# A change to a kernel

A Trainium2 kernel in Tile. Each change is traced through the code before it is run; then its result is given, and at the end why.

## The inputs

From the reference program:

~~~python
D_MODEL = 1024
BATCH = 1
SEQ = 256
DEPTH = 2
GRID_W = 64
CTX_LEN = 256
D_CONV = D_MODEL // 4
CONV_K = 3
D_GMLP = D_MODEL // 4
GMLP_GROUPS = 4
GMLP_CHUNK = 128
HEAD_DIM = 64
N_HEADS = D_MODEL // 128
N_KV_HEADS = N_HEADS // 4
Q_PER_KV = N_HEADS // N_KV_HEADS
WINDOW = 128
ATT_BLOCK = 128
ROPE_BASE = 10000.0
N_BRANCH = 3
D_FF_DENSE = ((8 * D_MODEL // 3) + 255) // 256 * 256
N_EXPERTS = 8
TOP_K = 2
D_FF_EXPERT = 7 * D_MODEL // 2
N_DENSE = (DEPTH + 1) // 2
N_MOE = DEPTH // 2
EPS = 1e-6
NEG_INF = -1e30
OFF_CONV = 0
OFF_GMLP = OFF_CONV + 3 * D_CONV
OFF_Q = OFF_GMLP + 2 * D_GMLP
OFF_K = OFF_Q + N_HEADS * HEAD_DIM
OFF_V = OFF_K + N_KV_HEADS * HEAD_DIM
OFF_GATE = OFF_V + N_KV_HEADS * HEAD_DIM
D_IN = OFF_GATE + N_BRANCH * D_MODEL
KV_W = N_KV_HEADS * HEAD_DIM
kernel_name = "hybrid_parallel_conv_gmlp_swa_moe_dit"
_drawn_inputs = setup_inputs
def setup_inputs(seed: int = 0) -> dict:
    key = jax.random.key(seed)
    ks = jax.random.split(key, 24)
    f32 = jnp.float32
    def nrm(k, shape, scale):
        return jax.random.normal(k, shape, f32) * scale
    D = D_MODEL
    return {
        "x": nrm(ks[0], (BATCH, SEQ, D), 1.0),
        "c": nrm(ks[1], (BATCH, D), 1.0),
        "ctx": nrm(ks[2], (BATCH, CTX_LEN, D), 1.0),
        "c_ctx": nrm(ks[3], (D,), 1.0),
        "w_mod": nrm(ks[4], (DEPTH, D, 6 * D), 0.5 * D ** -0.5),
        "b_mod": nrm(ks[5], (DEPTH, 6 * D), 0.01),
        "norm1_g": 1.0 + nrm(ks[6], (DEPTH, D), 0.05),
        "norm2_g": 1.0 + nrm(ks[7], (DEPTH, D), 0.05),
        "w_in": nrm(ks[8], (DEPTH, D, D_IN), D ** -0.5),
        "conv_w": nrm(ks[9], (DEPTH, CONV_K, D_CONV), CONV_K ** -0.5),
        "gmlp_ws": nrm(ks[10], (DEPTH, GMLP_GROUPS, GMLP_CHUNK, GMLP_CHUNK), GMLP_CHUNK ** -0.5),
        "gmlp_b": 1.0 + nrm(ks[11], (DEPTH, GMLP_GROUPS, GMLP_CHUNK), 0.05),
        "attn_sink": nrm(ks[12], (DEPTH, N_HEADS), 0.5),
        "w_br_conv": nrm(ks[13], (DEPTH, D_CONV, D), D_CONV ** -0.5),
        "w_br_gmlp": nrm(ks[14], (DEPTH, D_GMLP, D), D_GMLP ** -0.5),
        "w_br_attn": nrm(ks[15], (DEPTH, N_HEADS * HEAD_DIM, D), (N_HEADS * HEAD_DIM) ** -0.5),
        "w_out": nrm(ks[16], (DEPTH, D, D), D ** -0.5),
        "ffn_w_gu": nrm(ks[17], (N_DENSE, D, 2 * D_FF_DENSE), D ** -0.5),
        "ffn_w_d": nrm(ks[18], (N_DENSE, D_FF_DENSE, D), D_FF_DENSE ** -0.5),
        "moe_router": nrm(ks[19], (N_MOE, D, N_EXPERTS), D ** -0.5),
        "moe_w_gu": nrm(ks[20], (N_MOE, N_EXPERTS, D, 2 * D_FF_EXPERT), D ** -0.5),
        "moe_w_d": nrm(ks[21], (N_MOE, N_EXPERTS, D_FF_EXPERT, D), D_FF_EXPERT ** -0.5),
        "final_norm_g": 1.0 + nrm(ks[22], (D,), 0.05),
    }
def setup_inputs(seed=0):
    import zlib
    import numpy as np
    out = dict(_drawn_inputs(seed))
    spreads = {}
    factors = {'ctx': 11.53, 'gmlp_b': 4.459, 'attn_sink': 50.546}
    for name, (base, spread) in spreads.items():
        noise = np.random.default_rng([zlib.crc32(name.encode()), seed]).standard_normal(out[name].shape)
        drawn = base * np.exp(spread * noise) if base else spread * noise
        out[name] = __import__('jax').numpy.asarray(drawn.astype(out[name].dtype))
    for name, factor in factors.items():
        out[name] = (out[name] * factor).astype(out[name].dtype)
    return out
~~~

## The kernel

This version passes the check below. Parts that the changes do not touch are left out, as marked.

~~~python
import math
from contextlib import ExitStack
import numpy as np
import concourse.bass as bass
import concourse.tile as tile
from concourse import mybir
from concourse._compat import with_exitstack
F32 = mybir.dt.float32
F32R = mybir.dt.float32r
BF16 = mybir.dt.bfloat16
I32 = mybir.dt.int32
U32 = mybir.dt.uint32
AF = mybir.ActivationFunctionType
OP = mybir.AluOpType
D = 1024
KD = 8
NT = 512
NX = 256
# ... lines 19 to 22 left out
NE = 8
FE = 3584
NS = FE // 512
SLOTS = 192
# ... lines 27 to 42 left out
class Chunk:
    def __init__(self, ap, cols, pool=16):
        self.ap, self.cols, self.pool = ap, cols, pool
        self.raw = self.hi = self.lo = None
class Stream:
    def __init__(self, nc, chunks):
        self.nc, self.chunks = nc, chunks
# ... lines 50 to 52 left out
        self.held = []
# ... lines 54 to 58 left out
    def dma(self):
        while self.n_dma < len(self.chunks) and self.raw_slots:
            c = self.chunks[self.n_dma]
# ... lines 62 to 65 left out
    def conv_high(self):
        c = self.ready = self.chunks[self.n_conv]
        pool, th, _ = self.pair_slots[0]
        c.hi = pool.tile([128, 2048], F32R, name=th)
        self.nc.scalar.copy(c.hi[:, :c.cols], c.raw[:, :c.cols])
    def conv(self, upto):
        while self.n_conv < min(upto, len(self.chunks)) and self.pair_slots:
            c = self.chunks[self.n_conv]
            pool, th, tl = c.pair = self.pair_slots.pop(0)
            n = c.cols
            if self.ready is not c:
                c.hi = pool.tile([128, 2048], F32R, name=th)
            c.lo = pool.tile([128, 2048], F32R, name=tl)
            if self.ready is c:
                self.ready = None
            else:
                self.nc.scalar.copy(c.hi[:, :n], c.raw[:, :n])
            m = n * (16 - c.pool) // 16
            for eng, a, b in ((self.nc.vector, 0, m), (self.nc.gpsimd, m, n)):
                if a < b:
                    eng.tensor_tensor(c.lo[:, a:b], c.raw[:, a:b], c.hi[:, a:b].bitcast(F32), op=OP.subtract)
            self.raw_slots.append(c.slot)
            self.n_conv += 1
            self.dma()
    def take(self, n=1):
        self.pair_slots += [c.pair for c in self.held]
        self.conv(self.n_take + n)
        got = self.chunks[self.n_take:self.n_take + n]
        self.held = list(got)
# ... lines 95 to 97 left out
    def free(self, c):
        self.held.remove(c)
        self.pair_slots.append(c.pair)
        self.conv(self.n_take + self.lead)
@with_exitstack
def backbone_kernel(ctx, tc, xT, small, const, moe_const, gmw, gmb, modk, modd, wa, wg2, wg4, wo, fgu, fd, mgu, mdn, fing, out):
    nc = tc.nc
    ctx.enter_context(tc.manual_schedule())
    glob = ctx.enter_context(tc.tile_pool(name="glob", bufs=1))
    layer_stack = ExitStack()
    body = layer_stack.enter_context(tc.tile_pool(name="body", bufs=1, side="right"))
    ps = layer_stack.enter_context(tc.tile_pool(name="ps", bufs=1, space=bass.MemoryType.PSUM))
    def psum(tag):
        bufs = {"mm": 3, "sc": 2, "tp": 2, "pv": 1}[tag]
        return ps.tile([128, 512], F32, name=tag, bufs=bufs)
    mm = nc.tensor.matmul
# ... lines 114 to 128 left out
    sv = {n: sml[:, a:b] for n, (a, b) in SM.items()}
    def mixer_chunks(l):
        p = 8 if l else 16
        res = [Chunk(wa[l, j], 2048, 0 if l == 0 and j == 1 else p) for j in range(5)]
        res += [Chunk(wa[l, 5], 2048, p)]
        res += [Chunk(wg2[l, 8 + j], 1280, p) for j in range(8)]
        res += [Chunk(wa[l, j], 2048, p) for j in range(6, 8)]
        res += [Chunk(wg2[l, j], 1280, p) for j in range(8)]
        res += [Chunk(wg4[l, j], 1536, p) for j in range(8)]
        return res + [Chunk(wo[l, j], 2048, 0) for j in range(4)]
    chunks = mixer_chunks(0)
    for hf in range(2):
# ... lines 141 to 151 stand in the diff
        if not mod_rows:
            mod_rows.append(rawp.tile([128, 2048], F32, name="mraw").rearrange("p (t k) -> p t k", t=2))
        while loads[0] < min(upto, 2 * len(mod_order)):
            l, j = mod_order[loads[0] // 2]
            t = loads[0] % 2
            nc.sync.dma_start(mod_rows[0][:, t], modd[l * 24 + j][:, t * 1024:(t + 1) * 1024])
            loads[0] += 1
    def columns(w, l, i, vs, bias=0.0):
        for v in vs:
            for h in range(2):
                o = (modv if h else mcol)[:, l, v, i:i + 1]
                nc.vector.tensor_tensor_reduce(scr(), w[:, h * 512:(h + 1) * 512], crows[:, v, h * 512:(h + 1) * 512],
                                               scale=1.0, scalar=mcol[:, l, v, i:i + 1] if h else bias,
                                               op0=OP.mult, op1=OP.add, accum_out=o)
    def mod_piece(n, t, v, last):
# ... lines 167 to 169 left out
        loads[1] += last
    mod_order = [(0, j) for j in range(8, 24)] + [(1, j) for j in range(24)]
    background = []
    for n, (l, j) in enumerate(mod_order):
        nv = 2 if l == 0 or j < 8 else 1
        background += [lambda n=n, t=t, v=v, last=v == nv - 1: mod_piece(n, t, v, last) for t in range(2) for v in range(nv)]
    done = [0]
    def bg(n):
        for _ in range(min(n, len(background))):
# ... lines 179 to 197 left out
    st = Stream(nc, chunks)
    rawp = ctx.enter_context(tc.tile_pool(name="rawp", bufs=1))
# ... lines 200 to 202 left out
    front = front_stack.enter_context(tc.tile_pool(name="front", bufs=1, side="right"))
    crow_stack = ExitStack()
    crows = crow_stack.enter_context(tc.tile_pool(name="crows", bufs=1, side="right")).tile([128, 2, D], F32, name="crows")
    def scr(dt=F32):
        return front.tile([128, 512], dt, name="scr", bufs=10)
    def tiny(n=8, dt=F32):
        return glob.tile([128, n], dt, name="tiny", bufs=24)
    def rsqrt(nv, n):
        y, t = tiny(), tiny()
        nc.vector.tensor_scalar(y[:, :n].bitcast(I32), nv.bitcast(I32), -0.5, MAGIC, op0=OP.mult, op1=OP.add)
        for _ in range(3):
# ... lines 214 to 221 left out
    mkp = mk_stack.enter_context(tc.tile_pool(name="mkp", bufs=1))
    mkt = []
    def load_mk(j):
        mkt.append(mkp.tile([128, 2048], F32, name="mk", bufs=5))
        nc.sync.dma_start(mkt[j], modk[j])
    def square(k, n, pool=KD - 2):
        s = scr()
        dst = sq_acc[:, :n] if k == 0 else s[:, :n]
        nc.scalar.activation(dst, x[:, k, :n], AF.Square)
# ... lines 231 to 233 left out
    def silu(dst, src, t):
        nc.scalar.activation(t, src, AF.Tanh, scale=0.5)
        nc.vector.scalar_tensor_tensor(t, t, 1.0, src, op0=OP.add, op1=OP.mult)
        nc.vector.tensor_scalar(dst, t, 0.5, None, op0=OP.mult)
# ... lines 238 to 249 left out
    for g in range(4):
        p = psum("mm" if g < 3 else "sc")
        for i in range(4):
            v, kk = divmod(4 * g + i, KD)
            mm(p[:, i * 128:(i + 1) * 128], cTv[:, kk, v:v + 1].to_broadcast([128, 128]), ident, start=True, stop=True)
        cp.append(p)
# ... lines 256 to 259 left out
    for g in range(4):
        nc.scalar.copy(crows.rearrange("p v k -> p (v k)")[:, g * 512:(g + 1) * 512], cp[g])
    def inv_rms(nt, then=None):
        ss = psum("pv")
        for i in range(nt):
            mm(ss[:, i:i + 1], sq_acc[:, i * 128:(i + 1) * 128], ones[:, 0:1], start=True, stop=True)
# ... lines 266 to 344 left out
    def prod(p, wh, wl, ah, al, ks, n, first=True, last=True):
# ... lines 346 to 352 left out
    def block2(c, nn, acts=None, ks=range(KD), p=None):
# ... lines 354 to 356 left out
        for k in ks:
            for i in range(2):
                prod(p[i], lambda k: h[:, k, i * 128:i * 128 + 128], lambda k: g[:, k, i * 128:i * 128 + 128], ah, al, [k], nn,
                     first=k == 0, last=k == KD - 1)
        return p
    def mixer(l, kv, extra=()):
# ... lines 363 to 367 left out
        mp = mix_stack.enter_context(tc.tile_pool(name=f"mix{l}", bufs=1))
        mix = mp.tile([128, KD, n], F32, name="mix")
        q = {}
        yh, yl = {}, {}
# ... lines 372 to 384 left out
        def block(c, col, width, nn, acts=None):
# ... lines 386 to 401 left out
        for j in range(2):
            c = st.take()
            for i in range(2):
# ... lines 405 to 408 left out
                if j == 0 and i == 0:
# ... lines 410 to 416 left out
                    pt = psum("tp")
# ... lines 418 to 424 left out
        def att_q(j):
# ... lines 426 to 429 left out
            src = q[t][:, s * NX:(s + 1) * NX]
# ... lines 431 to 449 left out
        def att_b(j):
# ... lines 451 to 453 left out
            mx, nm, den, es = tiny(), tiny(), tiny(), tiny()
            if s == 0:
                p = [scr(), scr()]
                for i in range(2):
                    nc.vector.tensor_tensor_reduce(p[i], u["s"][i], mask[:, i, :], scale=0.125, scalar=-1e30, op0=OP.add, op1=OP.max,
                                                   accum_out=mx[:, i:i + 1])
# ... lines 460 to 463 left out
            else:
# ... lines 465 to 469 left out
                for i in range(2):
                    nc.scalar.activation(p[:, i * NX:(i + 1) * NX], sc[:, i, :], AF.Exp, bias=nm[:, i:i + 1], scale=0.125,
                                         accum_out=den[:, i:i + 1])
# ... lines 473 to 479 left out
        def att_c(j):
# ... lines 481 to 484 left out
            for g in range(nk // 2):
                pt = psum("tp")
# ... lines 487 to 496 left out
        def att_d(j):
# ... lines 498 to 503 left out
            if t not in yh:
                yh[t] = mp.tile([128, n], F32R, name="q", bufs=5)
                yl[t] = mp.tile([128, n], F32R, name="yl", bufs=4)
# ... lines 507 to 527 left out
        for g in range(ns):
            pg = psum("mm")
            for i in range(2):
                o = pg[:, i * NX:(i + 1) * NX]
                ts = slice((2 * g + i) * 128, (2 * g + i + 1) * 128)
# ... lines 533 to 560 left out
        for i in range(2):
            p = block(c, i * 128, 128, n)
            cc.append(mp.tile([128, n], F32, name="cc", bufs=2))
# ... lines 564 to 582 left out
        def gate_pass(kb, ah, al, first, ticks):
            for d in range(KD):
# ... lines 585 to 590 left out
                tg = scr()
# ... lines 592 to 643 left out
        for j in range(4):
# ... lines 645 to 647 left out
            for i in range(2):
                p = pp[i] if pp else block(c, i * 128, 128, n, acts)
                d = 2 * j + i
                for s in range(ns):
                    xs = x[:, d, s * NX:(s + 1) * NX]
                    nc.vector.scalar_tensor_tensor(xs, p[:, s * NX:(s + 1) * NX], mcolumn(l, s, 2, d), xs, op0=OP.mult, op1=OP.add)
# ... lines 654 to 657 left out
    def gelu2(p, n):
        s, t = scr(), scr()
        nc.scalar.activation(s[:, :n], p[:, :n], AF.Square)
# ... lines 661 to 679 left out
    fp = ffn_stack.enter_context(tc.tile_pool(name="ffn", bufs=1))
    for hf in range(2):
        ah, al = {}, {}
        for f in range(11):
# ... lines 684 to 687 left out
            if hf == 0 and f == 0:
                for k in range(KD):
                    for i, p in enumerate((pg, pu)):
                        prod(p, lambda k: h[:, k, i * 128:i * 128 + 128], lambda k: g[:, k, i * 128:i * 128 + 128], fh, fl, [k], NT,
                             first=k == 0, last=k == KD - 1)
            else:
                for i, p in enumerate((pg, pu)):
# ... lines 695 to 701 left out
            ah[f] = fp.tile([128, NT], F32R, name="ah", bufs=12)
            al[f] = fp.tile([128, NT], F32R, name="al", bufs=12)
            nc.scalar.copy(ah[f], t)
            nc.vector.tensor_tensor(al[f], t, ah[f].bitcast(F32), op=OP.subtract)
# ... lines 706 to 710 left out
        for d in range(8):
# ... lines 712 to 715 left out
            for s in range(2):
                xs = x[:, d, s * NX:(s + 1) * NX]
                nc.vector.scalar_tensor_tensor(xs, p[:, s * NX:(s + 1) * NX], mcolumn(0, s, 5, d), xs, op0=OP.mult, op1=OP.add)
# ... lines 719 to 725 left out
    pre = ctx.enter_context(tc.tile_pool(name="pre", bufs=1))
    mst = pre.tile([128, 256], F32, name="mst")
    nc.sync.dma_start(mst, moe_const)
    ltri, slots = mst[:, 0:128], mst[:, 128:256]
# ... lines 730 to 743 left out
    norm(1, NT, 0, 1, after=step)
# ... lines 745 to 747 left out
    nc.vector.tensor_tensor(rts, rt, modv[:, 1, 0, 32:40, None].to_broadcast([128, KD, 8]), op=OP.mult)
    rows = []
    def spread(i, g):
        p = psum("mm")
        for k in range(4):
            mm(p[:, k * 128:(k + 1) * 128], mcolumn(1, 0, i, 4 * g + k).to_broadcast([128, 128]), ident, start=True, stop=True)
        o = len(rows)
        rows.append(x[:, 2 * o:2 * o + 2, NX:])
        nc.scalar.copy(rows[o], p.rearrange("p (a b) -> p a b", a=2))
    def router_shift():
        p = psum("mm")
        for k in range(KD):
            mm(p[:, 0:8], mcolumn(1, 0, 3, k).to_broadcast([128, 128]), rt[:, k, :], start=k == 0, stop=k == KD - 1)
        nc.scalar.copy(rtc, p[:, 0:8])
# ... lines 762 to 770 stand in the diff
    rank = mo.tile([128, 2, 8], F32, name="rank")
    rank_h = mo.tile([128, 2, 8], F32, name="rank_h")
    cnt = mo.tile([128, 25], I32, name="cnt")
    none = mo.tile([128, 8], BF16, name="none")
    before, every = [scr(BF16)[:, 0:128] for _ in range(2)]
    nc.gpsimd.memset(none, 0.0)
    nc.gpsimd.memset(every, 1.0)
    nc.gpsimd.tensor_copy(before, ltri)
    pl = [psum("sc"), psum("sc")]
    def router(k):
# ... lines 781 to 784 left out
    ss = psum("pv")
    for i in range(2):
        mm(ss[:, i:i + 1], sq_acc[:, i * 128:(i + 1) * 128], ones[:, 0:1], start=True, stop=True)
    for k in range(3, KD):
        router(k)
    v = tiny()
    nc.vector.tensor_scalar(v[:, :2], ss[:, :2], -0.5 / D, -0.5 * EPS, op0=OP.mult, op1=OP.add)
    r = rsqrt(v[:, :2], 2)
    tms = {}
    quarters = [(0, 0), (1, 0), (0, 1), (1, 1)]
    def token_turn(n):
        i, g = quarters[n]
        p = tms[i, g] = psum("mm" if n < 3 else "tp")
        for k in range(4):
            nc.tensor.transpose(p[:, k * 128:(k + 1) * 128], x[:, 4 * g + k, i * 128:(i + 1) * 128], ident)
# ... lines 800 to 814 stand in the diff
    v8, fi, fh, oh, w = [mo.tile([128, 2, 8], F32, name=nm) for nm in ("v8", "fi", "fh", "oh", "wt")]
    for i in range(2):
        nc.vector.scalar_tensor_tensor(lg[:, i, :], pl[i][:, 0:8], r[:, i:i + 1], rtc, op0=OP.mult, op1=OP.add)
    for i in range(2):
        nc.vector.max(v8[:, i, :], lg[:, i, :])
    for i in range(2):
        nc.vector.max_index(i8[:, i, :], v8[:, i, :], lg[:, i, :])
    nc.vector.tensor_copy(fi[:, :, 0:2], i8[:, :, 0:2])
    where = slots[:, None, 0:8].to_broadcast([128, 2, 8])
    first, second = (fi[:, :, n:n + 1].to_broadcast([128, 2, 8]) for n in range(2))
    nc.vector.tensor_tensor(fh, where, first, op=OP.is_equal)
    nc.vector.tensor_tensor(oh, where, second, op=OP.is_equal)
# ... lines 827 to 837 left out
    nc.vector.tensor_scalar(rank, sel, -4096.0, 4096.0, op0=OP.mult, op1=OP.add)
    count, full = tiny(), tiny()
    nc.vector.tensor_tensor(rank, rank, prk[:, 0:16].rearrange("p (i e) -> p i e", i=2), op=OP.add)
    nc.vector.tensor_copy(count, prk[:, 16:24])
    nc.vector.tensor_scalar(full, prk[:, 16:24], 64.0, None, op0=OP.is_gt)
    nc.vector.scalar_tensor_tensor(rank_h, full[:, None, :].to_broadcast([128, 2, 8]), -128.0, rank, op0=OP.mult, op1=OP.add)
    token_scale(2)
    token_scale(3)
    g2r = mo.tile([128, D], F32, name="g2r")
    for g in range(2):
        p = psum("sc")
        for k in range(4):
            mm(p[:, k * 128:(k + 1) * 128], mcolumn(1, 0, 5, 4 * g + k).to_broadcast([128, 128]), ident, start=True, stop=True)
        nc.scalar.copy(g2r[:, g * 512:(g + 1) * 512], p)
    front_stack.close()
    layer_stack.close()
    mp = ctx.enter_context(tc.tile_pool(name="moe2", bufs=1, side="right", reuse_waits="tile"))
    pm = ctx.enter_context(tc.tile_pool(name="pm", bufs=1, space=bass.MemoryType.PSUM, reuse_waits="tile"))
    st.add_pairs(mp, ("w3",))
    st.lead = 4
    PG, PU, PO, PT = [pm.tile([128, 512], F32, name=nm) for nm in ("PG", "PU", "PO", "PT")]
    PY, PYO = [pm.tile([128, 2, 512], F32, name=nm) for nm in ("PY", "PYO")]
    X = {}
    post, items, pieces = [], [], []
    def run_post():
        while post:
            post.pop(0)()
    def item(bank):
        f = items.pop(0) if items else None
        if f is not None:
            f(bank)
# ... lines 869 to 923 stand in the diff
                    nc.vector.scalar_tensor_tensor(ts[b], p[:, b, :], gs[:, j:j + 1], g2r[:, bs], op0=OP.mult, op1=OP.mult)
                    nc.scalar.copy(yh[:, bs], ts[b])
# ... lines 926 to 941 stand in the diff
                go(False, 0, "Y", True)
            with c2.Else():
# ... lines 944 to 950 stand in the diff
    def modes(e, full, both, half, bank=None):
        with tc.If(full_[e] > 0) as c:
            full()
            if both is not None:
                with tc.If(half_[e] > 0) as c2:
                    both()
                if bank is not None:
                    with c2.Else():
                        idle(bank)
        with c.Else():
            half()
# ... lines 962 to 970 stand in the diff
    nc.vector.tensor_tensor(half, half, full, op=OP.subtract)
    nc.vector.tensor_copy(cnt[:, 8:16], full)
    nc.vector.tensor_scalar(half, half, 1.0, None, op0=OP.add)
    nc.vector.tensor_reduce(most[:, 0:1], count, axis=mybir.AxisListType.X, op=OP.max)
    nc.vector.tensor_copy(cnt[:, 16:24], half)
    nc.vector.tensor_copy(cnt[:, 24:25], most[:, 0:1])
    for d in range(KD):
        prep_x(0, d, (PU, PT, PO, PYO[:, 0])[d % 4])
        run_post()
    nc.vector.tensor_tensor(w[:, :, 0:1], v8[:, :, 1:2], v8[:, :, 0:1], op=OP.subtract)
    nc.scalar.activation(w[:, :, 1:2], w[:, :, 0:1], AF.Exp)
    nc.vector.tensor_scalar(w[:, :, 2:3], w[:, :, 1:2], 1.0, None, op0=OP.add)
    nc.vector.reciprocal(w[:, :, 3:4], w[:, :, 2:3])
    nc.vector.tensor_tensor(w[:, :, 4:5], w[:, :, 1:2], w[:, :, 3:4], op=OP.mult)
    nc.vector.tensor_tensor(gates, fh, w[:, :, 3:4].to_broadcast([128, 2, 8]), op=OP.mult)
    nc.vector.tensor_tensor(oh, oh, w[:, :, 4:5].to_broadcast([128, 2, 8]), op=OP.mult)
    nc.vector.tensor_tensor(gates, gates, oh, op=OP.add)
    def turn(src):
        for k in range(4):
            nc.tensor.transpose(PT[:, k * 128:(k + 1) * 128], src[:, k * 128:(k + 1) * 128], ident)
    def turn_o(src, bank):
        for k in range(4):
            nc.tensor.transpose(bank[:, k * 64:(k + 1) * 64], src[0:64, k * 128:(k + 1) * 128], ident[0:64, 0:64])
    def turned(e):
        hh, hl, hs = [mp.tile([128, 4, 128], F32R, name=nm) for nm in ("hh", "hl", "hs")]
        def full():
            nc.scalar.copy(hh.rearrange("p a b -> p (a b)"), PT)
            nc.vector.tensor_tensor(hl.rearrange("p a b -> p (a b)"), PT, hh.rearrange("p a b -> p (a b)").bitcast(F32), op=OP.subtract)
        def half(bank, to):
            p = bank[:, 0:256].rearrange("p (a b) -> p a b", a=4)
            nc.scalar.copy(to[:, :, 0:64], p)
            nc.vector.tensor_tensor(to[:, :, 64:128], p, to[:, :, 0:64].bitcast(F32), op=OP.subtract)
        modes(e, full, None, lambda: half(PT, hh))
        return hh, hl, hs, half
    def two_chunks(e, go, go_o, dst, dst_o, bank, more=None, then=None):
        cs = st.take(2)
        run_post()
        piece()
        for j in range(2):
            def both():
                go_o(j, cs[j], dst_o)
                if j == 0 and more is not None:
                    more()
            modes(e, lambda: go(j, cs[j], dst), both, lambda: go_o(j, cs[j], dst, True), dst_o)
            if j == 0:
                if then is not None:
                    then()
                st.free(cs[0])
                run_post()
        item(bank)
    def expert_products(e, p, more=None, then=None):
        xe = X[e]["x"]
        def views(c):
            return [a.rearrange("p (k c) -> p k c", k=4) for a in (c.hi, c.lo)]
        def go(j, c, p):
            h, l = views(c)
            for k in range(4):
                kk = 4 * j + k
                xh, xl = xe[:, kk, 0:128], xe[:, kk, 256:384]
                mm(p, xh, h[:, k, :], start=kk == 0, stop=False)
                mm(p, xl, h[:, k, :], start=False, stop=False)
                mm(p, xh, l[:, k, :], start=False, stop=kk == 7)
        def go_o(j, c, p, alone=False):
            for k in range(4):
                kk = 4 * j + k
                for n, w in enumerate(views(c)):
                    mm(p, xe[:, kk, 128:256], w[:, k, :], start=kk == 0 and n == 0, stop=kk == 7 and n == 1)
# ... lines 1038 to 1043 stand in the diff
            h, l = views(c)
# ... lines 1045 to 1060 stand in the diff
        nc.vector.tensor_tensor(dst[0:64], dst[0:64], p[0:64], op=OP.add)
# ... lines 1062 to 1088 stand in the diff
            post.append(lambda: got.setdefault("h", turned(d)))
# ... lines 1090 to 1096 stand in the diff
            expert_products(e, PG)
            tg, to, uo = moe_scr("tg", 1), moe_scr("to"), moe_scr("uo", 1)
            def full():
                nc.scalar.activation(tg, PG, AF.Tanh, scale=0.5)
                nc.vector.scalar_tensor_tensor(tg, tg, 1.0, PG, op0=OP.add, op1=OP.mult)
            modes(e, full, lambda: whole(uo, PO), lambda: whole(uo, PG))
            def gate():
                with tc.If(half_[e] > 0):
                    nc.scalar.activation(to[0:64], uo[0:64], AF.Tanh, scale=0.5)
# ... lines 1106 to 1112 stand in the diff
            modes(e, lambda: nc.vector.tensor_tensor(tg, tg, PU, op=OP.mult), lambda: last(PO), lambda: last(PU))
        else:
            run_post()
            rest()
        if n > 0:
# ... lines 1118 to 1145 stand in the diff
            nc.sync.dma_start(w, src)
            return w.rearrange("p (a c) -> p a c", c=512)
        for s in range(NS):
            for g, p in enumerate((PG, PU)):
                for j in range(2):
                    w = load(mgu[e, s, 2 * g + j])
                    for k in range(4):
                        mm(p[0:64, :], xs[:, 4 * j + k, :], w[:, k, :], start=j == 0 and k == 0, stop=j == 1 and k == 3)
            tg = moe_scr("tg", 1)
            nc.scalar.activation(tg[0:64], PG[0:64], AF.Tanh, scale=0.5)
            nc.vector.scalar_tensor_tensor(tg[0:64], tg[0:64], 1.0, PG[0:64], op0=OP.add, op1=OP.mult)
            nc.vector.tensor_tensor(tg[0:64], tg[0:64], PU[0:64], op=OP.mult)
            for k in range(4):
                nc.tensor.transpose(PT[:, k * 64:(k + 1) * 64], tg[0:64, k * 128:(k + 1) * 128], ident[0:64, 0:64])
            h = mp.tile([128, 4, 64], F32, name="hs")
            nc.vector.tensor_copy(h.rearrange("p a b -> p (a b)"), PT[:, 0:256])
            for j in range(2):
                w = load(mdn[e, s, j])
                for f in range(2):
                    for b in range(2):
                        mm(PY[0:64, b, :], h[:, 2 * j + f, :], w[:, 2 * f + b, :], start=s == 0 and j == 0 and f == 0, stop=s == NS - 1 and j == 1 and f == 1)
        y = [moe_scr(nm, 1) for nm in ("tg", "uo")]
        for g in range(2):
            nc.vector.tensor_scalar(y[g][0:64], PY[0:64, g, :], gs[0:64, 0:1], None, op0=OP.mult)
        for i in range(2):
            for g in range(2):
                mm(PO, pt[0:64, i * 128:(i + 1) * 128], y[g][0:64], start=True, stop=True)
                r = xt[:, i, g * 512:(g + 1) * 512]
                t = moe_scr("to")
                nc.vector.tensor_tensor(t, g2r[:, g * 512:(g + 1) * 512], PO, op=OP.mult)
                nc.vector.tensor_tensor(r, r, t, op=OP.add)
    with tc.If(most_ > SLOTS):
        for e in range(NE):
            with tc.If(load_count(e, 4) > SLOTS):
# ... lines 1180 to 1191 stand in the diff
    r = rsqrt(v[:, 0:2], 2)
# ... lines 1193 to 1199 stand in the diff
            else:
                nc.vector.scalar_tensor_tensor(o, xt[:, i, cs], r[:, i:i + 1], finr[:, cs], op0=OP.mult, op1=OP.mult)
            nc.sync.dma_start(out[i * 128:(i + 1) * 128, cs], o)
def shape_constants():
    f = np.float32
    ident = np.eye(128, dtype=f)
    rot = np.zeros((128, 128), f)
    for b in range(0, 128, 32):
        for i in range(16):
            rot[b + 16 + i, b + i] = -1.0
            rot[b + i, b + 16 + i] = 1.0
# ... lines 1211 to 1215 left out
    cos = np.cos(ang).astype(f).T
    sin = np.sin(ang).astype(f).T
# ... lines 1218 to 1225 left out
def layouts(i):
# ... lines 1227 to 1230 left out
    def cols(v):
        return v.reshape(-1, 128).T
    d = {}
    X = np.concatenate([i["x"][0], i["ctx"][0]], axis=0)
    d["xT"] = A(X.T.reshape(8, 128, 512).transpose(1, 0, 2).reshape(128, 4096))
# ... lines 1236 to 1254 left out
    for l in range(2):
# ... lines 1256 to 1258 left out
        wa.append(kmaj(a, 256))
# ... lines 1260 to 1262 left out
        wg2.append(np.concatenate([np.concatenate([g[0:8], bc], axis=2), np.concatenate([g[8:16], bg], axis=2)], axis=0))
        wg4.append(np.concatenate([g[16:24], ba], axis=2))
# ... lines 1265 to 1270 left out
    d["mgu"] = A(mg.reshape(8, 7, 4, 128, 2048))
    md = i["moe_w_d"][0].reshape(8, 7, 2, 2, 128, 1024).transpose(0, 1, 2, 4, 3, 5)
    d["mdn"] = A(md.reshape(8, 7, 2, 128, 2048))
    d["fing"] = A(i["final_norm_g"].reshape(1, 1024))
    return d
_INS = ["xT", "small", "const", "moe_const", "gmw", "gmb", "modk", "modd", "wa", "wg2", "wg4", "wo", "fgu", "fd", "mgu", "mdn", "fing"]
def kernel(**inputs):
    import concourse.bacc as bacc
    from concourse.bass_utils import run_bass_kernel_spmd
    lay = layouts({k: np.asarray(v) for k, v in inputs.items()})
    nc = bacc.Bacc("TRN2", target_bir_lowering=False, num_devices=1)
    arrays, args = {}, []
    for name in _INS:
        a = lay[name]
        arrays[f"in_{name}_dram"] = a
        args.append(nc.dram_tensor(f"in_{name}_dram", a.shape, mybir.dt.from_np(a.dtype), kind="ExternalInput").ap())
    args.append(nc.dram_tensor("out_0_dram", (NX, D), F32, kind="ExternalOutput").ap())
# ... lines 1288 to 1290 left out
    return r.results[0]["out_0_dram"].reshape(1, NX, D)
~~~

## The check

Each version is built for the chip and then run in the instruction-level simulator with its race detector on. The run must end, and the outputs must be finite and agree with the reference within bounds. A version can fail by a data race, a semaphore race, a deadlock, NaN or inf, wrong values, a read of memory that it has not written, or a refusal by the build. The simulator fills memory that was never written with NaN and refuses most reads of bytes that still belong to an earlier tile. Tile gives a tile its slot at its first write; tiles of one tag take their slots in the order in which the code first writes them, while other ready work may be reordered; a deadlock over slots is found when the kernel is built.

## Change 1, to the kernel above

~~~diff
--- before.py
+++ after.py
@@ -141,11 +141,14 @@
         chunks += [Chunk(fgu[hf * 11 + f], 2048, 16 if hf or f else 0) for f in range(11)]
         chunks += [Chunk(fd[hf, d], 1408) for d in range(8)]
     chunks += mixer_chunks(1)
+    steps = sorted((NS * e + 2 * s, e, s) for e in range(NE) for s in range(NS))
     for n in range(NE * NS + 1):
         if n < NE * NS:
-            chunks += [Chunk(mgu[n // NS, n % NS, j], 2048, 5) for j in range(4)]
+            _, e, s = steps[n]
+            chunks += [Chunk(mgu[e, s, j], 2048, 5) for j in range(4)]
         if n > 0:
-            chunks += [Chunk(mdn[(n - 1) // NS, (n - 1) % NS, j], 2048, 5 if n < NE * NS or j else 16) for j in range(2)]
+            _, e, s = steps[n - 1]
+            chunks += [Chunk(mdn[e, s, j], 2048, 5 if n < NE * NS or j else 16) for j in range(2)]
     mod_rows = []
     loads = [0, 0]
     def mod_load(upto):
@@ -762,9 +765,7 @@
     mixer(1, kv, [lambda i=i, g=g: spread(i, g) for i in (3, 4) for g in range(2)] + [router_shift])
     mo = ctx.enter_context(tc.tile_pool(name="moe", bufs=1))
     xt = mo.tile([128, 2, D], F32, name="xt")
-    acc = mo.tile([128, 2, D], F32, name="acc")
-    tmh = mo.tile([128, 2, D], F32R, name="tmh")
-    tml = mo.tile([128, 2, D], F32R, name="tml")
+    tm = mo.tile([128, 2, D], F32, name="tm")
     lg = mo.tile([128, 2, 8], F32, name="lg")
     sel = mo.tile([128, 2, 8], BF16, name="sel")
     gates = mo.tile([128, 2, 8], F32, name="gates")
@@ -800,15 +801,10 @@
         nc.scalar.copy(xt[:, i, g * 512:(g + 1) * 512], p)
     def token_scale(n):
         i, g = quarters[n]
-        t, p = acc[:, i, g * 512:(g + 1) * 512], tms[i, g]
-        tms[i, g] = t
+        t, p = tm[:, i, g * 512:(g + 1) * 512], tms[i, g]
         tv, pv_ = (a.rearrange("p (a b) -> p a b", a=2) for a in (t, p))
         nc.vector.scalar_tensor_tensor(tv, pv_, r[:, i:i + 1], rows[2 + g], op0=OP.mult, op1=OP.mult)
         nc.gpsimd.tensor_tensor(tv, tv, rows[g], op=OP.add)
-        nc.scalar.copy(tmh[:, i, g * 512:(g + 1) * 512], t)
-    def token_low(i, g):
-        o = slice(g * 512, (g + 1) * 512)
-        nc.vector.tensor_tensor(tml[:, i, o], tms[i, g], tmh[:, i, o].bitcast(F32), op=OP.subtract)
     token_turn(0)
     token_turn(1)
     i8 = mo.tile([128, 2, 8], U32, name="i8")
@@ -869,55 +865,64 @@
     def piece():
         if pieces:
             pieces.pop(0)()
+    TOGETHER = NS - 3
     def prep_p(e, bank=None):
-        P = mp.tile([128, 2, 384], F32R, name="P")
+        P = mp.tile([128, 2, NX], F32, name="P")
         for i in range(2):
-            wide = P[:, i, :].rearrange("p (a b) -> p a b", b=128)[:, 0:3:2, :]
-            nc.vector.tensor_scalar(wide, slots[:, None, :].to_broadcast([128, 2, 128]), rank[:, i, e:e + 1], None, op0=OP.is_equal)
+            nc.vector.tensor_scalar(P[:, i, 0:128], slots, rank[:, i, e:e + 1], None, op0=OP.is_equal)
             side = P[:, i, 128:256].rearrange("p (a b) -> p a b", a=2)
             nc.vector.tensor_scalar(side, slots[:, None, 0:64].to_broadcast([128, 2, 64]), rank_h[:, i, e:e + 1], None, op0=OP.is_equal)
-        X[e] = dict(P=P, x=mp.tile([128, KD, 2 * SLOTS], F32R, name="Xe", bufs=2))
+        X[e] = dict(P=P, x=mp.tile([128, KD, 2 * SLOTS], F32R, name="Xe", bufs=3))
     def prep_x(e, d, bank):
         P = X[e]["P"]
-        for h, tm in enumerate((tmh, tml)):
-            for i in range(2):
-                mm(bank[:, h * NX:(h + 1) * NX], tm[:, i, d * 128:(d + 1) * 128], P[:, i, h * 128:h * 128 + NX], start=i == 0, stop=i == 1)
-        o = X[e]["x"][:, d].rearrange("p (h t) -> p h t", h=2)
-        b = bass.AP(tensor=bank.tensor, offset=bank.offset, ap=[list(bank.ap[0]), [320, 2], [1, SLOTS]])
-        if d % 2:
-            post.append(lambda: nc.scalar.copy(o, b))
-        else:
-            post.append(lambda: nc.vector.tensor_copy(o, b))
+        for i in range(2):
+            mm(bank[:, 0:SLOTS], tm[:, i, d * 128:(d + 1) * 128], P[:, i, 0:SLOTS], start=i == 0, stop=i == 1)
+        xe = X[e]["x"][:, d]
+        def split():
+            nc.scalar.copy(xe[:, 0:SLOTS], bank[:, 0:SLOTS])
+            for o, a, b in ((256, 0, 128), (192, 128, 192)):
+                nc.vector.tensor_tensor(xe[:, o:o + b - a], bank[:, a:b], xe[:, a:b].bitcast(F32), op=OP.subtract)
+        post.append(split)
     def prep_g(e, bank):
-        P = X[e]["P"].bitcast(F32)
+        P = X[e]["P"]
         for s in range(2):
             for i in range(2):
                 mm(bank[:, s:s + 1], P[:, i, s * 128:(s + 1) * 128], gates[:, i, e:e + 1], start=i == 0, stop=i == 1)
-        X[e]["g"] = gs = mp.tile([128, 2], F32, name="gs", bufs=2)
+        X[e]["g"] = gs = mp.tile([128, 2], F32, name="gs", bufs=3)
         post.append(lambda: nc.vector.tensor_copy(gs, bank[:, 0:2]))
     def prep_t(e, bank):
-        P = X[e]["P"].bitcast(F32)
+        P = X[e]["P"]
         for s in range(2):
             for i in range(2):
                 nc.tensor.transpose(bank[:, s * NX + i * 128:s * NX + (i + 1) * 128], P[:, i, s * 128:(s + 1) * 128], ident)
-        X[e]["T"] = pt = mp.tile([128, 2, NX], F32R, name="Pt", bufs=2)
+        X[e]["T"] = pt = mp.tile([128, 2, NX], F32, name="Pt", bufs=3)
         post.append(lambda: nc.scalar.copy(pt.rearrange("p a b -> p (a b)"), bank))
+    def tiles(e):
+        return (("Y", PY, 0, full_[e]), ("YO", PYO, 1, half_[e]))
+    def drain(e, s):
+        for nm, p, j, cond in tiles(e):
+            if s == 0:
+                X[e][nm] = mp.tile([128, D], F32, name=nm, bufs=2)
+            y, g = X[e][nm], X[e]["g"][:, j:j + 1]
+            with tc.If(cond > 0):
+                for b in range(2):
+                    o = y[:, b * 512:(b + 1) * 512]
+                    if s == 0:
+                        nc.vector.tensor_scalar(o, p[:, b, :], g, None, op0=OP.mult)
+                    else:
+                        nc.vector.scalar_tensor_tensor(o, p[:, b, :], g, o, op0=OP.mult, op1=OP.add)
     def scale_y(e):
-        def go(nm, p, gs, cond):
-            X[e][nm] = yh, yl = [mp.tile([128, D], F32R, name=nm + h) for h in "hl"]
-            src = p.rearrange("p a b -> p (a b)")
+        for nm, _, _, cond in tiles(e):
+            y = X[e][nm]
             with tc.If(cond > 0):
-                nc.scalar.mul(yh, src, gs)
-                nc.vector.scalar_tensor_tensor(yl, src, gs, yh.bitcast(F32), op0=OP.mult, op1=OP.subtract)
-        gs = X[e]["g"]
-        go("Y", PY, gs[:, 0:1], full_[e])
-        go("YO", PYO, gs[:, 1:2], half_[e])
+                nc.vector.tensor_tensor(y, y, g2r, op=OP.mult)
     def scale_last():
         e = NE - 1
         gs = X[e]["g"]
         ts = [moe_scr("to"), moe_scr("to")]
-        for nm, p, j, cond in (("Y", PY, 0, full_[e]), ("YO", PYO, 1, half_[e])):
-            X[e][nm] = yh, yl = [mp.tile([128, D], F32R, name=nm + h) for h in "hl"]
+        for nm, p, j, cond in tiles(e):
+            both = mp.tile([128, KD, 2 * SLOTS], F32R, name="Xe", bufs=3).rearrange("p a b -> p (a b)")
+            X[e][nm] = yh, yl = both[:, 0:D], both[:, D:2 * D]
             with tc.If(cond > 0):
                 for b in range(2):
                     bs = slice(b * 512, (b + 1) * 512)
@@ -926,16 +931,13 @@
                 for b in range(2):
                     bs = slice(b * 512, (b + 1) * 512)
                     nc.vector.tensor_tensor(yl[:, bs], ts[b], yh[:, bs].bitcast(F32), op=OP.subtract)
-    def residual(i, g):
-        a, r = (v[:, i, g * 512:(g + 1) * 512] for v in (acc, xt))
-        nc.gpsimd.tensor_tensor(a, a, g2r[:, g * 512:(g + 1) * 512], op=OP.mult)
-        nc.vector.tensor_tensor(r, r, a, op=OP.add)
-    def scatter(e, i, g, bank, dst=None):
-        pt = X[e]["T"]
+    def scatter(e, i, g, bank, pt=None):
+        pt = pt or X[e]["T"]
         ts, gs = slice(i * 128, (i + 1) * 128), slice(g * 512, (g + 1) * 512)
         def go(first, s, nm, last):
-            for n, y in enumerate(X[e][nm]):
-                mm(bank, pt[:, s, ts], y[:, gs], start=first and n == 0, stop=last and n == 1)
+            ys = X[e][nm] if isinstance(X[e][nm], tuple) else (X[e][nm],)
+            for n, y in enumerate(ys):
+                mm(bank, pt[:, s, ts], y[:, gs], start=first and n == 0, stop=last and n == len(ys) - 1)
         with tc.If(full_[e] > 0) as c:
             with tc.If(half_[e] > 0) as c2:
                 go(True, 1, "YO", False)
@@ -944,7 +946,7 @@
                 go(True, 0, "Y", True)
         with c.Else():
             go(True, 1, "YO", True)
-        a = (acc if dst is None else dst)[:, i, gs]
+        a = xt[:, i, gs]
         post.append(lambda: nc.vector.tensor_tensor(a, a, bank, op=OP.add))
     def idle(bank):
         mm(bank[0:8, 0:8], none, none, start=True, stop=True)
@@ -962,9 +964,6 @@
     def moe_scr(nm, bufs=2):
         return mp.tile([128, 512], F32, name=nm, bufs=bufs)
     prep_p(0)
-    for i, g in quarters:
-        token_low(i, g)
-    nc.gpsimd.memset(acc, 0.0)
     half, most = tiny(), tiny()
     nc.vector.tensor_scalar(half, count, 128.0, None, op0=OP.is_gt)
     nc.vector.tensor_copy(cnt[:, 0:8], count)
@@ -1038,6 +1037,8 @@
         two_chunks(e, go, go_o, p, PO, PT, more, then)
     def down(e, s, h3):
         hh, hl, hs, _ = h3
+        first = e < NE - 1 or s <= TOGETHER
+        last = e < NE - 1 or s < TOGETHER or s == NS - 1
         def views(c):
             return [a.rearrange("p (f b c) -> p f b c", f=2, b=2) for a in (c.hi, c.lo)]
         def go(j, c, p):
@@ -1045,16 +1046,16 @@
             for f in range(2):
                 ff = 2 * j + f
                 for b in range(2):
-                    mm(p[:, b, :], hh[:, ff, :], h[:, f, b, :], start=s == 0 and ff == 0, stop=False)
+                    mm(p[:, b, :], hh[:, ff, :], h[:, f, b, :], start=first and ff == 0, stop=False)
                     mm(p[:, b, :], hh[:, ff, :], l[:, f, b, :], start=False, stop=False)
-                    mm(p[:, b, :], hl[:, ff, :], h[:, f, b, :], start=False, stop=s == NS - 1 and ff == 3)
+                    mm(p[:, b, :], hl[:, ff, :], h[:, f, b, :], start=False, stop=last and ff == 3)
         def go_o(j, c, p, alone=False):
             src = hh if alone else hs
             for f in range(2):
                 ff = 2 * j + f
                 for n, w in enumerate(views(c)):
                     for b in range(2):
-                        mm(PYO[:, b, :], src[:, ff, :], w[:, f, b, :], start=s == 0 and ff == 0 and n == 0, stop=s == NS - 1 and ff == 3 and n == 1)
+                        mm(PYO[:, b, :], src[:, ff, :], w[:, f, b, :], start=first and ff == 0 and n == 0, stop=last and ff == 3 and n == 1)
         two_chunks(e, go, go_o, PY, PYO[:, 0], PU)
     def whole(dst, p):
         nc.scalar.copy(dst[0:64], p[64:128])
@@ -1062,27 +1063,27 @@
     engines = [mybir.EngineType.PE, mybir.EngineType.DVE, mybir.EngineType.Activation, mybir.EngineType.SP]
     def load_count(e, n):
         return nc.values_load(cnt[0:1, e:e + 1], engines=engines[:n], min_val=0, max_val=NX, skip_runtime_bounds_check_because="only compared")
+    def scatters(e):
+        return [None] * 2 + [lambda bank, i=i, g=g: scatter(e, i, g, bank) for i in range(2) for g in range(2)]
     full_, half_ = [], []
     most_ = load_count(24, 4)
     t = None
     for n in range(NE * NS + 1):
-        e, s = divmod(n, NS)
-        d, ds = divmod(n - 1, NS)
+        _, e, s = steps[n] if n < NE * NS else (0, NE, 0)
+        _, d, ds = steps[n - 1]
         if s == 0 and e < NE:
             full_.append(load_count(8 + e, 3))
             half_.append(load_count(16 + e, 3))
-            items += [None] * 4
-            if e > 0:
-                items += [lambda bank, e=e, i=i, g=g: scatter(e - 1, i, g, bank) for i in range(2) for g in range(2)]
-            else:
-                items += [lambda bank: prep_g(0, bank), lambda bank: prep_t(0, bank), None, None]
-            if e + 1 == NE:
-                items += [None] * 3 + [lambda bank, i=i, g=g: residual(i, g) for i in range(2) for g in range(2)]
-            else:
-                items += [None, lambda bank, e=e: prep_p(e + 1)]
+            if e == 0:
+                items += [lambda bank: prep_g(0, bank), lambda bank: prep_t(0, bank)]
+            elif e > 1:
+                items += scatters(e - 2) + [None] * 2
+            if e + 1 < NE:
+                items += [lambda bank, e=e: prep_p(e + 1)]
                 items += [lambda bank, e=e, k=k: prep_x(e + 1, k, bank) for k in range(KD)]
                 items += [lambda bank, e=e: prep_g(e + 1, bank), lambda bank, e=e: prep_t(e + 1, bank)]
-                items += [None]
+        if e == NE - 1 and s == TOGETHER:
+            items += scatters(e - 1)[:4] + scatters(e)[1:]
         got = {}
         if n > 0:
             modes(d, lambda: turn(t[0]), None, lambda: turn_o(t[1], PT))
@@ -1090,7 +1091,7 @@
         def more():
             turn_o(t[1], PG)
         def rest():
-            if s == 0 or e == NE:
+            if d != e:
                 modes(d, lambda: None, more, lambda: idle(PT), PT)
             modes(d, lambda: None, lambda: got["h"][3](PG, got["h"][2]), lambda: None)
         if e < NE:
@@ -1106,7 +1107,7 @@
                     nc.vector.scalar_tensor_tensor(to[0:64], to[0:64], 1.0, uo[0:64], op0=OP.add, op1=OP.mult)
             post.append(gate)
         if e < NE:
-            expert_products(e, PU, more if s else None, rest if n else None)
+            expert_products(e, PU, more if d == e else None, rest if n else None)
             def last(u):
                 whole(uo, u)
                 nc.vector.tensor_tensor(to[0:64], to[0:64], uo[0:64], op=OP.mult)
@@ -1118,28 +1119,32 @@
             if n == NE * NS - 1:
                 st.lead = 1
             down(d, ds, got["h"])
-            if ds == NS - 1 and e < NE:
+            if d < NE - 1 or ds < TOGETHER:
+                pieces.append(lambda d=d, ds=ds: drain(d, ds))
+            if ds == (NS if d < NE - 1 else TOGETHER) - 1:
                 pieces.append(lambda d=d: scale_y(d))
         t = (tg, to)
     finr = rawp.tile([128, 2048], F32, name="raw1")[:, :D]
     nc.sync.dma_start(finr, bass.AP(tensor=fing.tensor, offset=fing.offset, ap=[[0, 128], [1, D]]))
+    ptr = mp.tile([128, 2, NX], F32R, name="Pt", bufs=3)
+    nc.scalar.copy(ptr, X[NE - 1]["T"])
     scale_last()
     def spill(e):
         P = mp.tile([128, 2, 64], F32, name="P")
         for i in range(2):
             nc.vector.tensor_scalar(P[:, i, :], slots[:, 0:64], float(SLOTS), rank[:, i, e:e + 1], op0=OP.add, op1=OP.is_equal)
-        xs = mp.tile([128, KD, 64], F32, name="Xe", bufs=2)
+        room = mp.tile([128, KD, 2 * SLOTS], F32, name="Xe", bufs=3)
+        xs, pt = room[:, :, 0:64], room[:, 0, 64:64 + NX]
         for d in range(KD):
-            for n, (tm, i) in enumerate((tm, i) for tm in (tmh, tml) for i in range(2)):
-                mm(PO[:, 0:64], tm[:, i, d * 128:(d + 1) * 128].bitcast(F32), P[:, i, :], start=n == 0, stop=n == 3)
+            for i in range(2):
+                mm(PO[:, 0:64], tm[:, i, d * 128:(d + 1) * 128], P[:, i, :], start=i == 0, stop=i == 1)
             nc.vector.tensor_copy(xs[:, d, :], PO[:, 0:64])
         for i in range(2):
             mm(PO[0:64, 0:1], P[:, i, :], gates[:, i, e:e + 1], start=i == 0, stop=i == 1)
-        gs = mp.tile([128, 2], F32, name="gs", bufs=2)
+        gs = mp.tile([128, 2], F32, name="gs", bufs=3)
         nc.vector.tensor_copy(gs[0:64, 0:1], PO[0:64, 0:1])
         for i in range(2):
             nc.tensor.transpose(PT[0:64, i * 128:(i + 1) * 128], P[:, i, :], ident)
-        pt = mp.tile([128, NX], F32, name="Xe", bufs=2)
         nc.vector.tensor_copy(pt[0:64, :], PT[0:64, :NX])
         def load(src):
             w = rawp.tile([128, 2048], F32, name="raw0")
@@ -1180,12 +1185,12 @@
                 spill(e)
     for g in range(2):
         for i in range(2):
-            scatter(NE - 1, i, g, (PU, PT, PG, PO)[2 * i + g], xt)
+            scatter(NE - 1, i, g, (PU, PT, PG, PO)[2 * i + g], ptr)
         run_post()
     ss = tiny()
     for g in range(2):
         for i in range(2):
-            nc.scalar.activation(acc[:, i, g * 512:(g + 1) * 512], xt[:, i, g * 512:(g + 1) * 512], AF.Square, accum_out=ss[:, 2 * g + i:2 * g + i + 1])
+            nc.scalar.activation(tm[:, i, g * 512:(g + 1) * 512], xt[:, i, g * 512:(g + 1) * 512], AF.Square, accum_out=ss[:, 2 * g + i:2 * g + i + 1])
     v = tiny()
     nc.vector.tensor_tensor(v[:, 0:2], ss[:, 0:2], ss[:, 2:4], op=OP.add)
     nc.vector.tensor_scalar(v[:, 0:2], v[:, 0:2], -0.5 / D, -0.5 * EPS, op0=OP.mult, op1=OP.add)
@@ -1193,7 +1198,7 @@
     for i in range(2):
         for g in range(2):
             cs = slice(g * 512, (g + 1) * 512)
-            o = acc[:, i, cs]
+            o = tm[:, i, cs]
             if i and g:
                 nc.gpsimd.tensor_scalar(o, xt[:, i, cs], r[:, i:i + 1], None, op0=OP.mult)
                 nc.gpsimd.tensor_tensor(o, o, finr[:, cs], op=OP.mult)
~~~

### Trace

1. The diff, in order.
- `chunks`: MoE weight chunks now follow `steps`, sorted by `NS*e + 2*s`.
- `acc`, `tmh`, `tml` become one F32 `tm`; `token_scale` loses its high copy and `token_low` goes.
- `prep_p`: `P` becomes F32 [128, 2, 256]; `Xe` gets bufs 3.
- `prep_x`: one F32 product into `bank[:, 0:192]`, then a split on the way out.
- `prep_g`, `prep_t`: tags `gs` and `Pt` get bufs 3.
- `drain`, `scale_y`: PY and PYO are added into SBUF `Y`/`YO` (bufs 2) after each step.
- `scale_last`: keeps its halves in two `Xe` tiles. `residual` goes; `scatter` adds into `xt`.
- `down`: new `first` and `last`.
- Main loop: `items`, `rest`, `more` and `pieces` change; `scatters` is new.
- Tail: `ptr`, `spill` and the final scatters and norm.

2. The order of `steps`, with NS = 7. Keys of expert e are 7e, 7e+2, ..., 7e+12. The first trips are e0s0, s1, s2, s3 (0, 2, 4, 6), then e1s0 (7), e0s4 (8), e1s1 (9), e0s5, e1s2, e0s6 (12), e1s3 (13), e2s0 (14). The end is e7s0 (49), e6s4, e7s1, e6s5, e7s2, e6s6 (54), e7s3 (55), e7s4 (57), e7s5, e7s6 (61). No keys tie. Chunks and main loop both use `steps[n]` and `steps[n - 1]`, so the four `mgu` and two `mdn` chunks match the three `st.take(2)` calls.

3. Is n = 0 safe with `steps[-1]`? It gives d = 7, so `more if d == e` is None; `rest if n else None` is None, and both `if n > 0` blocks are skipped. Later, `rest` covers the switch of expert through `d != e`, as `more` covers the equal case. Closed.

4. Is expert 1's `Xe` ready by e1s0? Each step calls `item` three times, but n = 0 has no down, so e0's four steps give 2 + 9 = 11 slots. Up to the last `prep_x`, the queue holds `prep_g(0)`, `prep_t(0)`, `prep_p(1)` and eight `prep_x(1, k)`: exactly 11. The last split sits in `post` and `run_post()` comes ahead of the first product of e1s0. In later periods 21 slots face at most 2 + 19 items. Closed by that count.

5. Does the new `Xe` layout match its readers? `split` writes high 0:192, low of 0:128 to 256:384, and low of 128:192 to 192:256. `go` reads 0:128 and 256:384; `go_o` reads 128:256, high beside low. All 384 columns are written. The bank columns 0:192 are written by the products. F32 `tm` meets F32 `P`, and the writes from PSUM go to SBUF on ScalarE and VectorE, which the Trainium skill's PSUM page allows. The layout holds.

6. Could a new group overwrite PY before it is drained? `down` queues `drain`; the next step's `two_chunks` for PG pops it through `piece()`, well before the next `down`. Every step before e7s4 has `first` and `last` true, so each group is whole. At e7: s = 4 starts (4 <= 4), s = 5 continues, s = 6 stops. No drain is queued for those three, and no other expert's down comes between them. Drain at s == 0 uses `tensor_scalar` to write `Y` before later steps read it under the same condition. Closed.

7. Slots of `Y`, `Pt`, `gs`. For e2: `drain(0, 6)` is popped at e2s0's PG and `scale_y(0)` at its PU. `scatters(0)` has two Nones, so its scatters take slots 2 to 5 of the period. `drain(2, 0)`, which wants a third `Y`, is popped at slot 6. `Pt(0)`, `Pt(1)`, `Pt(2)` live together in three slots, and `Pt(3)` comes after the scatters. `gs` ends earlier still. These rotations fit.

8. Tail tiles. `scale_last` holds two `Xe` tiles until the final scatters, and each `spill(e)` asks for one more. Can the eight rooms starve? Slots come from a free pool; two are held and one is free, taken and returned by each `spill`. `pt` lives inside `room`, columns 64 to 320 of a 384-column row, so one tile suffices. `both` has 8 * 384 = 3072 columns, and 2048 are used. `ptr` is F32R, written by `scalar.copy`, and meets the F32R `yh`, `yl`. A pure round-robin would block at the second spill, but the free-pool allocator does not impose that. No failure is shown here.

9. Expert coverage: are all four quarters scattered for every expert? At `s == 0`, `elif e > 1` queues `scatters(e - 2)`, so e = 2..7 covers experts 0 to 5, each with four lambdas. Experts 6 and 7 rely on `items += scatters(e - 1)[:4] + scatters(e)[1:]` at e7s4. `scatters` returns six entries: None, None, (0,0), (0,1), (1,0), (1,1). For expert 6, `[:4]` keeps None, None, (0,0), (0,1). The entries (1,0) and (1,1) are cut off. For expert 7, `[1:]` keeps None and all four.

10. Slots at the end: the e7s4, e7s5 and e7s6 steps give nine, and the last down one more. The nine items run as None, None, 6(0,0), 6(0,1), None, 7(0,0), 7(0,1), 7(1,0), 7(1,1). `scale_y(6)` is popped at slot 1 and `scale_y(7)` at slot 4, so those that exist are in time. Is 6(1, g) added elsewhere? The final loop calls only `scatter(NE - 1, ...)`, and `spill` handles tokens of rank 192 and up. The old code queued all four quarters of `e - 1` at each new expert. Nothing in the diff adds expert 6 for i = 1.

11. Size of the loss. `xt[:, 1, :]` holds output tokens 128 to 255. With top 2 of 8 experts, roughly a quarter of those 128 tokens choose expert 6 under an even spread. Each loses `gate * g2r * y`, an entire expert's contribution to all 1024 columns. The values stay finite, as `xt` is otherwise complete. The final norm scales the row but does not restore the missing part.

12. The norm tail: `tm` is reused for Square and for `o`, after its last `prep_x` or `spill` read; Tile tracks the tile's accesses. Removing `memset(acc)` leaves no reader, since `xt` is written by `token_turn`. `g2r` is applied once, in `scale_y`, in `scale_last` or, for spilled tokens, in `spill`. Closed.

13. Weighing: the order, the PSUM groups and the slots hold on the printed lines; the `Xe` use in the tail leaves a smaller doubt over slots. The truncated slice at e7s4 is certain on every schedule and needs no race. The forecast is a run that ends with finite outputs in which tokens 128 to 255 routed to expert 6 lack its contribution.

Verdict before the run: it gives wrong values (chance of passing: 4 in 100).

### Result

The version deadlocked.

~~~text
DeadlockException: Deadlock detected!
Tile Xe_25336 (needed by I-25325, BassTileConditionalBlock from kernel.py::1182) is waiting for a slot of tag 'Xe' (without tag= or offset=, a tile's tag is its name) of pool 'moe2' (bufs=3); only 2 of that tag's slots are held (by Xe_25309, Xe_25317), but this control-flow block can't start until as many are free as its body uses.
If the tiles on a line above must be live at the same time, raise bufs= for their tag or give some of them another tag.
  line 1293, in kernel: with tile.TileContext(nc) as tc:
~~~

## Trying a fix

The waiting `Xe_25336` belongs to the conditional block from line 1182, by the hunk offsets `with tc.If(most_ > SLOTS):`. Its body traces `spill` eight times, and each call makes a `room` of tag `Xe`. The message says the block starts only when as many slots are free as its body uses. `Xe_25309` and `Xe_25317` are evidently `scale_last`'s two `both` tiles, read by the final scatters behind the block, so one of three slots is free. Step 8 counted one room at a time. Sharing one `room` keeps the design and needs exactly one slot; `gs` and `P` have no holder past the block. Separately, step 9 is right: `scatters(e - 1)[:4]` drops expert 6's last two quarters. Nine entries must keep all eight scatters, hence `[1:]` and `[2:]`.

~~~diff
--- before.py
+++ after.py
@@ -1084,5 +1084,5 @@
                 items += [lambda bank, e=e: prep_g(e + 1, bank), lambda bank, e=e: prep_t(e + 1, bank)]
         if e == NE - 1 and s == TOGETHER:
-            items += scatters(e - 1)[:4] + scatters(e)[1:]
+            items += scatters(e - 1)[1:] + scatters(e)[2:]
         got = {}
         if n > 0:
@@ -1130,9 +1130,9 @@
     nc.scalar.copy(ptr, X[NE - 1]["T"])
     scale_last()
+    room = mp.tile([128, KD, 2 * SLOTS], F32, name="Xe", bufs=3)
     def spill(e):
         P = mp.tile([128, 2, 64], F32, name="P")
         for i in range(2):
             nc.vector.tensor_scalar(P[:, i, :], slots[:, 0:64], float(SLOTS), rank[:, i, e:e + 1], op0=OP.add, op1=OP.is_equal)
-        room = mp.tile([128, KD, 2 * SLOTS], F32, name="Xe", bufs=3)
         xs, pt = room[:, :, 0:64], room[:, 0, 64:64 + NX]
         for d in range(KD):
~~~

The block now wants one `Xe` slot, and one is free. Tile orders reuse of `room` between spills. At e7s4 the nine slots run one None, then expert 6 in slots 1 to 4 and expert 7 in 5 to 8; `scale_y(6)` is emitted at the head of slot 1 and `scale_y(7)` at slot 4, ahead of their readers. The remaining risk is a fault hidden behind the deadlock, such as a race or precision in the new paths. Chance of passing: 83 in 100.

The patched version gave wrong values.

~~~text
output 0 (1, 256, 1024): relative error 5.824e-01 (under 2e-2 is asked for); farthest at (0, 151, 200): 7.25710391998291 for -0.17742913961410522
~~~

### A second try, on top of the first

The first cause stands: the deadlock is gone, and the wrong values are another fault that it hid. The change queues `prep_g(0)` and `prep_t(0)` first, where the old code had four `None` entries. At n = 0 the gate product's item is `prep_g(0)`; the up product's item is `prep_t(0)`, transposing into PT with the copy to `pt` left in `post`. No `down` follows at n = 0, so no `run_post()` comes before n = 1, where `turn` or `turn_o` overwrites PT. `Pt` of expert 0 thus copies turned activations, and its scatters add wrong sums over all tokens, 151 among them. A repair can empty `post` before that turn. Delaying `prep_t(0)` one slot would push the last `prep_x` of expert 1 past its first product.

~~~diff
--- before.py
+++ after.py
@@ -1087,4 +1087,6 @@
         got = {}
         if n > 0:
+            if n == 1:
+                run_post()
             modes(d, lambda: turn(t[0]), None, lambda: turn_o(t[1], PT))
             post.append(lambda: got.setdefault("h", turned(d)))
~~~

At n = 1 only the copy of `Pt` is pending: `gate` already ran with the up product. Emitting it first makes Tile hold the turn until PT is read. Every later step has a `down`, whose `run_post()` empties PT before the next turn, and its own item uses PU. The eleven slots stay intact and no tile is added. A further hidden numeric fault is the remaining risk. Chance of passing: 88 in 100.

The patched version passed the check.

The run confirms that both faults are gone; it was not on a chip. The patch cures them and gives up only separate rooms for successive spills. Nothing printed shows whether any expert passed `SLOTS`, so the run need not have used `room`. `[1:]` and `[2:]` ran only with other hunks. Try 2's "`turn` or `turn_o` overwrites PT" holds in full for `turn` alone: `turn_o` writes columns 0 to 255, which `scatter` leaves unread when `full_[0]` is 0.

## Why change 1 failed

As the message puts it, this conditional block can't start until as many `Xe` slots are free as its body uses, a rule that only the message states; the body's exact count is not printed, and all three is likely. Earlier, `scale_last` used other tags (`Yh`, `Yl`, `YOh`, `YOl`), so likely nothing held `Xe` across the block.

For PT the rule is program order: Tile cannot protect a read that the code places in `post` behind the next write. The four leading `None` entries used to keep both slots of n = 0 empty.

On a chip. The build stops while the instructions are being ordered, so no program exists and nothing reaches a chip.

The trace in hindsight. Step 8 found the right spot and dismissed it: "two are held and one is free, taken and returned by each `spill`." It assumed that slots come back one at a time inside the block; "the free-pool allocator does not impose that" answers only the round-robin question. The printed code showed eight `room` requests inside one `tc.If(most_ > SLOTS)` and two `Xe` tiles read after it. A block is scheduled as one unit, so its needs had to be set against the single free slot.

The second fault could be read from the code. Step 4 noted that n = 0 has no down and counted eleven slots for eleven items, but asked only about `Xe`. It did not follow the PT read of `prep_t(0)` to the first `run_post()` after it, which comes behind the turn of n = 1.

Steps 9 and 10 hold: `scatters(e - 1)[:4]` drops both i = 1 quarters of expert 6, and nothing else adds them. The build stopped first, and the first try mended this together with the deadlock, so that loss was not run on its own.

Step 13 carried step 8's error on in "the slots hold on the printed lines", and its forecast of a run that ends is false: the build refused the version.

To carry over. When a change keeps tiles of a tag live across a conditional block, compare the slots left free with all that the block's whole body requests under that tag (at most its `bufs`: the earlier kernel passed with sixteen requests over two slots), including nested calls in an unrolled loop, not with one call at a time. When it moves work that defers its read of a bank, find the first flush after it and check that no write to that bank is emitted before, above all in the first trip, where parts of the loop are skipped.
